# A change to a kernel

A Trainium2 kernel in Tile. Each change is traced through the code before it is run; then its result is given, and at the end why.

## The inputs

From the reference program:

~~~python
D_MODEL = 1024
BATCH = 1
SEQ = 2048
DEPTH = 1
DEC_BATCH = 1
DEC_SEQ = 64
PAST_LEN = 4096
CHUNK = 64
QBLK = 128
SB_HEADS = 8
SB_HEAD_DIM = 128
SB_WIDTH = SB_HEADS * SB_HEAD_DIM
POOL_WINDOWS = (2, 4, 8, 16)
POOL_GROUPS = len(POOL_WINDOWS)
POOL_WIDTH = D_MODEL
POOL_GROUP_DIM = POOL_WIDTH // POOL_GROUPS
POOL_BUF = max(POOL_WINDOWS) - 1
IN_COLS = 4 * SB_WIDTH + 2 * POOL_WIDTH + 2 * D_MODEL
EPS = 1e-6
kernel_name = "stickbreak_pool_gated_hybrid_step"
_drawn_inputs = setup_inputs
def setup_inputs(seed: int = 0) -> dict:
    key = jax.random.key(seed)
    ks = jax.random.split(key, 13)
    f = jnp.float32
    nrm = lambda k, s, sc: jax.random.normal(k, s, f) * sc
    return {
        "x_prompt": nrm(ks[0], (BATCH, SEQ, D_MODEL), 1.0),
        "x_sample": nrm(ks[1], (DEC_BATCH, DEC_SEQ, D_MODEL), 1.0),
        "cache_k": nrm(ks[2], (DEPTH, DEC_BATCH, PAST_LEN, SB_HEADS, SB_HEAD_DIM), 1.0),
        "cache_v": nrm(ks[3], (DEPTH, DEC_BATCH, PAST_LEN, SB_HEADS, SB_HEAD_DIM), 1.0),
        "state_pool": nrm(ks[4], (DEPTH, DEC_BATCH, POOL_BUF, POOL_WIDTH), 1.0),
        "norm_g": 1.0 + nrm(ks[5], (DEPTH, D_MODEL), 0.05),
        "w_in": nrm(ks[6], (DEPTH, D_MODEL, IN_COLS), D_MODEL ** -0.5),
        "w_pool": nrm(ks[7], (DEPTH, POOL_GROUPS, POOL_GROUP_DIM, POOL_GROUP_DIM), POOL_GROUP_DIM ** -0.5),
        "pool_scale": 1.0 + nrm(ks[8], (DEPTH, POOL_WIDTH), 0.1),
        "w_br_a": nrm(ks[9], (DEPTH, SB_WIDTH, D_MODEL), SB_WIDTH ** -0.5),
        "w_br_b": nrm(ks[10], (DEPTH, POOL_WIDTH, D_MODEL), POOL_WIDTH ** -0.5),
        "w_out": nrm(ks[11], (DEPTH, D_MODEL, D_MODEL), D_MODEL ** -0.5),
        "final_g": 1.0 + nrm(ks[12], (D_MODEL,), 0.05),
    }
def setup_inputs(seed=0):
    import zlib
    import numpy as np
    out = dict(_drawn_inputs(seed))
    spreads = {}
    factors = {'cache_k': 5.235}
    for name, (base, spread) in spreads.items():
        noise = np.random.default_rng([zlib.crc32(name.encode()), seed]).standard_normal(out[name].shape)
        drawn = base * np.exp(spread * noise) if base else spread * noise
        out[name] = __import__('jax').numpy.asarray(drawn.astype(out[name].dtype))
    for name, factor in factors.items():
        out[name] = (out[name] * factor).astype(out[name].dtype)
    return out
~~~

## The kernel

This version passes the check below. Parts that the changes do not touch are left out, as marked.

~~~python
from contextlib import ExitStack
import concourse.bass as bass
import concourse.tile as tile
from concourse import bass_utils, mybir
from concourse.masks import make_identity
from concourse._compat import with_exitstack
F32 = mybir.dt.float32
F32R = mybir.dt.float32r
AF = mybir.ActivationFunctionType
ALU = mybir.AluOpType
PSUM = bass.MemoryType.PSUM
DRAM = bass.MemoryType.DRAM
P = 128
D = 1024
KT = D // P
H = 8
DH = 128
SEQ = 2048
DEC = 64
PAST = 4096
RA = SEQ // 2 + DEC
RB = SEQ // 2
R = SEQ + DEC
WINDOWS = (2, 4, 8, 16)
BUF = 15
EPS = 1e-6
SCALE = DH ** -0.5
NEG = -1e30
OFF_Q, OFF_K, OFF_V, OFF_GA, OFF_U, OFF_GB, OFF_M = (i * 1024 for i in range(7))
GROUPS_A = ((0, 512), (512, 256), (768, 320))
GROUPS_B = ((0, 512), (512, 512))
FINE_A = ((0, 256), (256, 256), (512, 256), (768, 320))
FINE_B = ((0, 256), (256, 256), (512, 256), (768, 256))
NR = 352
WFORMS = ("b11", "b21", "t2", "t1", "t3", "b22", "t4")
# ... lines 36 to 42 left out
):
    nc = tc.nc
    E = mybir.EngineType
# ... lines 46 to 51 left out
    dram = ctx.enter_context(tc.tile_pool(name="dram", bufs=1, space=DRAM))
    aT_d = dram.tile([D, R], F32, name="aT_d")
    bT_d = dram.tile([D, R], F32, name="bT_d")
    gb_d = dram.tile([D, R], F32, name="gb_d")
    sm_d = dram.tile([2 * D, R], F32, name="sm_d")
    mp_d = dram.tile([D, R], F32, name="mp_d")
    m_d = dram.tile([D, R], F32, name="m_d")
    tw_d = dram.tile([3, 4, D // 2, D // 2], F32, name="tw_d")
    const = ctx.enter_context(tc.tile_pool(name="const", bufs=1))
    ident = const.tile([P, P], F32, name="ident")
    make_identity(nc, ident)
    identr = const.tile([P, P], F32R, name="identr")
    rstd = const.tile([P, 17], F32, name="rstd")
    def split(hi, lo, src, eng=None):
        if eng == "v":
            nc.vector.tensor_copy(hi, src)
        else:
            nc.scalar.copy(hi, src)
        (nc.gpsimd if eng == "g" else nc.vector).tensor_tensor(lo, src, hi.bitcast(F32), op=ALU.subtract)
    def rsqrt_of_mean(out, ss, tmp):
        v = tmp[0]
        nc.vector.tensor_scalar(v, ss, 1.0 / D, EPS, op0=ALU.mult, op1=ALU.add)
        nc.scalar.activation(tmp[1], v, AF.Sqrt)
        nc.vector.reciprocal(out, tmp[1])
        nc.vector.tensor_tensor(tmp[1], out, out, op=ALU.mult)
        nc.vector.tensor_tensor(tmp[1], tmp[1], v, op=ALU.mult)
        nc.vector.tensor_scalar(tmp[1], tmp[1], -0.5, 1.5, op0=ALU.mult, op1=ALU.add)
        nc.vector.tensor_tensor(out, out, tmp[1], op=ALU.mult)
    def row_tile(half, i):
        if half == 0 and i == 8:
            return xs, DEC
        r0 = half * 1024 + i * P
        return xp[r0:r0 + P], P
    clock = [0.0]
    waiting = []
    def mm_ns(n):
        return max(107.0, n * 0.4167)
    def defer(delay, fn):
        waiting.append((clock[0] + delay, fn))
    def settle(final=False):
        due = True
        while due:
            due = [w for w in waiting if final or w[0] <= clock[0]]
            for w in due:
                waiting.remove(w)
                clock[0] += w[1]() or 0.0
    def run(*gens):
        gens = [[g, t, 0.0] for g, t in gens if g is not None]
        while gens:
            g = min(gens, key=lambda x: x[2] / x[1])
            try:
                ns = next(g[0])
                g[2] += ns
                clock[0] += ns
            except StopIteration:
                gens.remove(g)
            settle()
    def chain(*gs):
        for g in gs:
            yield from g
    def take(gen, ns):
        t = 0.0
        while t < ns:
            try:
                d = next(gen)
            except StopIteration:
                return
            t += d
            yield d
    with ExitStack() as front:
        pool = front.enter_context(tc.tile_pool(name="front", bufs=1, side="left"))
        psum = front.enter_context(tc.tile_pool(name="fpsum", bufs=2, space=PSUM))
        sidex = ExitStack()
        side = sidex.enter_context(tc.tile_pool(name="side", bufs=1, side="right"))
        attx = ExitStack()
        attp = attx.enter_context(tc.tile_pool(name="attp", bufs=1, side="right"))
        def stage(name):
            return side.tile([P, 528], F32, name=name, tag="st", bufs=4)
        def outgoing(name):
            return pool.tile([P, 512], F32, name=name, tag="out", bufs=3)
        mask2 = side.tile([P, DEC], F32R, name="mask2")
        ident2 = side.tile([P, DEC], F32, name="ident2")
        pscale = side.tile([P, KT], F32, name="pscale")
        icnt = side.tile([P, 16], F32, name="icnt")
        hist = side.tile([P, KT, BUF], F32, name="hist")
        shist = side.tile([P, KT, BUF], F32, name="shist")
        ss = pool.tile([P, 17], F32, name="ss")
        sq = [pool.tile([P, 17], F32, name=f"sq{i}") for i in range(2)]
        nc.vector.memset(ss, 1.0)
        nc.scalar.activation(sq[0], ss, AF.Sqrt)
        hhi = pool.tile([P, KT, RA], F32R, name="hhi")
        hlo = pool.tile([P, KT, RA], F32R, name="hlo")
        def square_sum(c, b, m, xt):
            jk = attp.tile([P, 528], F32, name="jk", tag="be", bufs=8)
            acc = pool.tile([P, 1], F32, name="acc", tag="acc", bufs=4)
            nc.scalar.activation(jk[0:m, 0:512], xt[0:m, 0:512], AF.Square,
                                 accum_out=ss[0:m, c:c + 1] if b == 0 else acc[0:m])
            if b == 1:
                nc.vector.tensor_tensor(ss[0:m, c:c + 1], ss[0:m, c:c + 1], acc[0:m], op=ALU.add)
        def root(c0, n):
            rsqrt_of_mean(rstd[:, c0:c0 + n], ss[:, c0:c0 + n], [t[:, c0:c0 + n] for t in sq])
        def load_x(half, i, b, t):
            src, m = row_tile(half, i)
            nc.sync.dma_start(t[0:m, 0:512], src[:, b * 512:(b + 1) * 512])
            return m
        def gain_row():
            ones = side.tile([P, P], F32, name="ones", tag="sgs", bufs=2)
            nc.gpsimd.memset(ones[0:1], 1.0)
            row = attp.tile([P, 2, 512], F32, name="g_row", tag="v", bufs=4)
            nc.sync.dma_start(row[0:1], norm_g[0:1].rearrange("o (b c) -> o b c", b=2))
            return ones, row
        def spread_gain(ones, row):
            for b in range(2):
                gain0.append(psum.tile([P, 512], F32, name="att"))
                nc.tensor.matmul(gain0[b], ones[0:1], row[0:1, b], start=True, stop=True)
        def normalise(half, i, b, m, xt, gain):
            c = half * 9 + i
            x = xt[0:m, 0:512]
            nc.vector.scalar_tensor_tensor(x, x, rstd[0:m, c:c + 1], gain[b][0:m, 0:512],
                                           op0=ALU.mult, op1=ALU.mult)
        def turned_h(m, xt, name="tr"):
            tr = psum.tile([P, 512], F32, name=name)
            trv = tr.rearrange("p (j r) -> p j r", j=4)
            for j in range(4):
                nc.tensor.transpose(trv[:, j, 0:m], xt[0:m, j * P:(j + 1) * P], ident[0:m, 0:m])
            return trv[:, :, 0:m]
        def block_h(t, i, b, m):
            return t[:, b * 4:b * 4 + 4, i * P:i * P + m]
        def transposed_h(i, b, m, xt):
            split(block_h(hhi, i, b, m), block_h(hlo, i, b, m), turned_h(m, xt))
            return 436.0
        x0 = {}
        gain0 = []
        def rows0(i):
            return DEC if i == 8 else P
        def fetch_x0(i, bs=(0, 1)):
            for b in bs:
                if i < 4:
                    xt = attp.tile([P, 512], F32, name="xt", tag=("khi", "klo")[b], bufs=4)
                elif i < 6:
                    xt = attp.tile([P, 512], F32, name="xt", tag=("kraw", "vraw")[b], bufs=2)
                else:
                    if b == 0:
                        x0[i] = attp.tile([P, 2, 512], F32, name="xt2", tag="v", bufs=4)
                    xt = x0[i][:, b]
                load_x(0, i, b, xt)
                x0[i, b] = xt
        def squares_x0(i):
            for b in range(2):
                square_sum(i, b, rows0(i), x0[i, b])
        def normalise_x0(i):
            for b in range(2):
                normalise(0, i, b, rows0(i), x0[i, b], gain0)
        def stats1():
            for i in range(8):
                for b in range(2):
                    xt = stage("xs")
                    load_x(1, i, b, xt)
                    square_sum(9 + i, b, P, xt)
                yield 1.0
            root(9, 8)
        x1 = {}
        gain1 = []
        def fetch_x1(i):
            for b in range(2):
                x1[i, b] = attp.tile([P, 528], F32, name="xb", tag="be", bufs=8)
                load_x(1, i, b, x1[i, b])
        def ready_x1(i):
            for b in range(2):
                normalise(1, i, b, P, x1[i, b], gain1)
        def prepare_h1():
            for b in range(2):
                gain1.append(attp.tile([P, 513], F32, name="g_bc", tag="om", bufs=3))
                nc.sync.dma_start(gain1[b][:, 0:512], norm_g[0:1, b * 512:(b + 1) * 512].broadcast_to([P, 512]))
            for i in range(4):
                fetch_x1(i)
            ready_x1(0)
        def build_h1(i0, i1):
            for i in range(i0, i1):
                if i < 7:
                    ready_x1(i + 1)
                for b in range(2):
                    yield transposed_h(i, b, P, x1[i, b])
                if i < 4:
                    fetch_x1(i + 4)
        def raw_w(col, k, spare=False):
            if spare:
                raw = attp.tile([P, 513], F32, name="raws", tag="om", bufs=3)[:, 0:512].rearrange("p (k c) -> p k c", k=4)
            else:
                raw = pool.tile([P, 4, P], F32, name="raw", tag="raw", bufs=3)
            nc.sync.dma_start(raw, win[:, col:col + P].rearrange("(k p) c -> p k c", p=P)[:, k:k + 4, :])
            return raw
        def form_w(spare=False):
            if spare:
                return [attp.tile([P, KT, P], F32R, name=nm, tag="a", bufs=2) for nm in ("wqhi", "wqlo")]
            return [pool.tile([P, KT, P], F32R, name=nm, tag=nm, bufs=2) for nm in ("whi", "wlo")]
        def load_w(col, eng=None, spare=False):
            whi, wlo = form_w(spare)
            for k in range(0, KT, 4):
                split(whi[:, k:k + 4], wlo[:, k:k + 4], raw_w(col, k), eng)
            return whi, wlo
        def proj(groups, slabs, eng=None, ws=()):
            ws = list(ws) + [load_w(col, eng, n == 2) for n, (col, _) in enumerate(slabs) if n >= len(ws)]
            for g, (c0, n) in enumerate(groups):
                for (whi, wlo), (_, evac) in zip(ws, slabs):
                    ps = psum.tile([P, 512], F32, name="pj")
# ... lines 258 to 265 left out
        def groups_of(half):
            return GROUPS_A if half == 0 else GROUPS_B
        def slab_ns(half):
            return 24 * sum(mm_ns(n) for _, n in groups_of(half))
        def gate_evac(half, dst, row, silu):
            def evac(g, c0, n, ps):
                s = outgoing("sgm")
                nc.scalar.activation(s[:, 0:n], ps[:, 0:n], AF.Sigmoid)
                if silu:
                    nc.vector.tensor_tensor(s[:, 0:n], ps[:, 0:n], s[:, 0:n], op=ALU.mult)
                r0 = half * RA + c0
                nc.sync.dma_start(dst[row:row + P, r0:r0 + n], s[:, 0:n])
            return evac
        def merge_gate(half, c):
            return (OFF_M + c * P, gate_evac(half, sm_d, c * P, False))
        def branch_gate(half, c):
            return (OFF_GB + c * P, gate_evac(half, gb_d, c * P, True))
        def pool_group(half, gi):
# ... lines 284 to 286 left out
            wraw = pool.tile([P, 2, 256], F32, name="wraw", tag="raw", bufs=3)
            nc.sync.dma_start(wraw, w_pool[0, gi].rearrange("(k p) c -> p k c", p=P))
            wphi = side.tile([P, 2, 256], F32R, name="wphi")
            wplo = side.tile([P, 2, 256], F32R, name="wplo")
            split(wphi, wplo, wraw)
            def pooled(hi, lo, t0, n, ext, start):
                cur, width = ext, 1
                while width < w:
                    nxt = side.tile([P, 528], F32, name=f"s{2 * width}")
# ... lines 296 to 305 left out
                nc.vector.scalar_tensor_tensor(res, res, 1.0 / w, ext[:, BUF + b0:BUF + n],
                                               op0=ALU.mult, op1=ALU.subtract)
                split(hi[:, t0:t0 + n], lo[:, t0:t0 + n], cur[:, BUF:BUF + n])
            def evac_u(s):
                c = gi * 2 + s
                def evac(g, c0, n, ps):
                    hi = side.tile([P, 512], F32R, name="phi", tag="qhi", bufs=3)
                    lo = side.tile([P, 512], F32R, name="plo", tag="qlo", bufs=3)
# ... lines 314 to 316 left out
                    npr = min(n, 1024 - c0)
                    if g == 0 and half == 0:
                        nc.gpsimd.memset(ext[:, 0:BUF], 0.0)
                    else:
                        nc.vector.tensor_copy(ext[:, 0:BUF], hist[:, c, :])
                    nc.scalar.copy(ext[:, BUF:BUF + npr], ps[:, 0:npr])
                    nc.vector.tensor_copy(hist[:, c, :], ext[:, npr:npr + BUF])
                    if half == 1 and last:
                        defer(2500, lambda: tail_out(c, hist[:, c, :], pool_prompt))
                    if npr < n:
# ... lines 327 to 331 left out
                        pooled(hi, lo, npr, DEC, es, False)
                    pooled(hi, lo, 0, npr, ext, half == 0 and g == 0)
                    if s == 1:
                        for t in range(2):
                            row, r0 = (gi * 2 + t) * P, half * RA + c0
                            gates[t, g] = attp.tile([P, 528], F32, name="gbl", tag="be", bufs=8)
# ... lines 338 to 341 left out
            def mapped(g, c0, n, s):
                r0 = half * RA + c0
                c = gi * 2 + s
                pb = psum.tile([P, 512], F32, name="z")
# ... lines 346 to 357 left out
        def tail_out(c, src, dst):
            tr = psum.tile([P, 512], F32, name="tr")
            nc.tensor.transpose(tr[0:BUF, 0:P], src, ident)
            t = side.tile([P, P], F32, name="tl", tag="sgs", bufs=2)
            nc.scalar.copy(t[0:BUF], tr[0:BUF, 0:P])
            nc.sync.dma_start(dst[0, 0, :, c * P:(c + 1) * P], t[0:BUF])
            return 107.0
        def constants():
            nc.vector.tensor_copy(identr, ident)
            mtmp = side.tile([P, P], F32, name="mtmp", tag="sgs", bufs=2)
            nc.gpsimd.memset(mtmp, 0.0)
            nc.gpsimd.affine_select(out=mtmp, in_=mtmp, compare_op=ALU.is_gt, fill=NEG, base=0,
                                    pattern=[[-1, P]], channel_multiplier=1)
            for src, dst in ((mtmp, mask2), (ident, ident2)):
                nc.vector.tensor_copy(dst[0:DEC], src[0:DEC, 0:DEC])
                nc.vector.tensor_copy(dst[DEC:P], src[DEC:P, DEC:P])
            for i in range(16):
                nc.gpsimd.memset(icnt[:, i:i + 1], 1.0 / (i + 1))
        def load_state():
# ... lines 377 to 381 left out
            def turned():
                tr = psum.tile([P, 512], F32, name="tr")
                for c in range(KT):
                    nc.tensor.transpose(tr[:, c * 16:c * 16 + BUF], sts[c // 4][0:BUF, c % 4 * P:(c % 4 + 1) * P],
                                        ident[0:BUF, 0:BUF])
                nc.vector.tensor_copy(shist, tr[:, 0:P].rearrange("p (c b) -> p c b", c=KT)[:, :, 0:BUF])
            defer(20000, turned)
        kvd = {}
        heads = {}
        turn = [0]
        sq_d = [dram.tile([P, DEC], F32, name=f"sq_d{i}") for i in range(H)]
        sg_d = [dram.tile([P, DEC], F32, name=f"sg_d{i}") for i in range(H)]
        sk_d = [dram.tile([P, DEC], F32, name=f"sk_d{i}") for i in range(H)]
        sv_d = [dram.tile([DEC, P], F32, name=f"sv_d{i}") for i in range(H)]
        def kchunk():
            return (attp.tile([P, 512], F32R, name="khi", tag="khi", bufs=4),
                    attp.tile([P, 512], F32R, name="klo", tag="klo", bufs=4))
        def vchunk():
            t = attp.tile([P, 2, 512], F32R, name="v", tag="v", bufs=4)
            return t[:, 0], t[:, 1]
        def natural(src, rows, dst):
            tr = psum.tile([P, 512], F32, name="tr")
            nt = (rows + P - 1) // P
            m = min(rows, P)
            for j in range(nt):
                nc.tensor.transpose(tr[0:m, j * P:(j + 1) * P], src[:, j * m:(j + 1) * m], ident)
            nat = outgoing("nat")
            nc.scalar.copy(nat[0:m, 0:nt * P], tr[0:m, 0:nt * P])
            for t in dst:
                nc.sync.dma_start(t.rearrange("(j p) d -> p j d", p=m),
                                    nat[0:m, 0:nt * P].rearrange("p (j d) -> p j d", d=P))
            return nat
        def later_rows(src, dst):
            def rows():
                natural(src, DEC, dst)
                return 107.0
            defer(2500, rows)
        def head_proj(half, hd, fine=False, ws=()):
# ... lines 420 to 423 left out
            def staged(g, c0, n, ps):
                st = stage("kst")
                nc.scalar.copy(st[:, 0:n], ps[:, 0:n])
                return st, min(n, 1024 - c0), c0 // 512, c0 % 512
            def spill(kind, c, o, src):
                if half == 0:
                    if o == 0:
                        kvd[kind, hd, c] = dram.tile([P, 512], F32, name=f"{kind}d{hd}_{c}")
                    n = src.shape[-1]
                    nc.sync.dma_start(kvd[kind, hd, c][:, o:o + n], src)
            def evac_k(g, c0, n, ps):
                st, npr, c, o = staged(g, c0, n, ps)
                if o == 0:
                    out["k"][c0h + c] = kchunk()
                khi, klo = out["k"][c0h + c]
                split(khi[:, o:o + npr], klo[:, o:o + npr], st[:, 0:npr], "v")
                spill("k", c, o, st[:, 0:npr])
                if npr < n:
                    nc.sync.dma_start(sk_d[hd], st[:, npr:n])
                def rows():
                    r0 = half * 1024 + c0
                    natural(st[:, 0:npr], npr, [kp[r0:r0 + npr, hd, :]])
                    if npr < n:
                        later_rows(st[:, npr:n], [ksm[:, hd, :]])
                    return npr * 0.85
                defer(6500 if fine else 2500, rows)
            def evac_v(g, c0, n, ps):
                st, npr, c, o = staged(g, c0, n, ps)
                if o == 0:
                    out["v"][c0h + c] = vchunk()
                vhi, vlo = out["v"][c0h + c]
                def rows():
                    r0 = half * 1024 + c0
                    nat = natural(st[:, 0:npr], npr, [vp[r0:r0 + npr, hd, :]])
                    split(vhi[:, o:o + npr], vlo[:, o:o + npr], nat[:, 0:npr], "v")
                    spill("v", c, o, nat[:, 0:npr])
                    if npr < n:
                        later_rows(st[:, npr:n], [vsm[:, hd, :], sv_d[hd]])
                    return npr * 0.85
                defer(6500 if fine else 2500, rows)
            def evac_q(g, c0, n, ps):
                npr = min(n, 1024 - c0)
                blk, b0 = c0h + c0 // 512, c0 % 512
                if b0 == 0:
                    out["q"][blk] = (side.tile([P, 512], F32R, name="qhi", tag="qhi", bufs=3),
                                     side.tile([P, 512], F32R, name="qlo", tag="qlo", bufs=3))
                qhi, qlo = out["q"][blk]
                split(qhi[:, b0:b0 + npr], qlo[:, b0:b0 + npr], ps[:, 0:npr])
                if npr < n:
                    t = side.tile([P, P], F32, name="qsm", tag="sgs", bufs=2)
                    nc.scalar.copy(t[:, 0:DEC], ps[:, npr:n])
                    nc.sync.dma_start(sq_d[hd], t[:, 0:DEC])
            def evac_g(g, c0, n, ps):
                npr = min(n, 1024 - c0)
                blk, b0 = c0h + c0 // 512, c0 % 512
                if b0 == 0:
                    turn[0] += 1
                    out["g"][blk] = side.tile([P, 528], F32, name="sga", tag=f"s{2 << turn[0] % 4}")
# ... lines 482 to 484 left out
                if npr < n:
                    t = side.tile([P, P], F32, name="gsm", tag="sgs", bufs=2)
                    nc.scalar.activation(t[:, 0:DEC], ps[:, npr:n], AF.Sigmoid)
                    nc.vector.tensor_tensor(t[:, 0:DEC], ps[:, npr:n], t[:, 0:DEC], op=ALU.mult)
                    nc.sync.dma_start(sg_d[hd], t[:, 0:DEC])
            if fine:
                yield from proj(FINE_B if half else FINE_A,
                                [(OFF_K + col, evac_k), (OFF_V + col, evac_v), (OFF_Q + col, evac_q)], None if half else "g", ws)
            else:
                yield from proj(groups, [(OFF_K + col, evac_k)])
# ... lines 495 to 498 left out
        def strictly_causal(t, fill):
            nc.gpsimd.affine_select(out=t, in_=t, compare_op=ALU.is_gt, fill=fill, base=0,
                                    pattern=[[-1, P]], channel_multiplier=1)
        def complements(carry):
            om = attp.tile([P, 513], F32, name="om", tag="om", bufs=3)
            if carry is None:
                nc.gpsimd.memset(om[:, 512:513], 1.0)
            else:
                nc.gpsimd.tensor_copy(om[:, 512:513], carry)
            return om
        def weights_of_block(z, off, om, diag=False, be=None, ahead=None):
            if be is None:
                be = attp.tile([P, 528], F32, name="be", tag="be", bufs=8)
            nc.scalar.activation(om[:, off:512], z[:, off:512], AF.Sigmoid, scale=-SCALE)
            nc.scalar.activation(be[:, off:512], z[:, off:512], AF.Sigmoid, scale=SCALE)
            if diag:
                strictly_causal(om[:, 384:512], 1.0)
                strictly_causal(be[:, 384:512], 0.0)
            if ahead is not None:
                ahead()
            rev = om[:, off:513][:, ::-1]
            nc.vector.tensor_tensor_scan(rev, rev, rev, 1.0, op0=ALU.mult, op1=ALU.bypass)
            nxt = attp.tile([P, 1], F32, name="carry", tag="carry", bufs=10)
# ... lines 522 to 524 left out
        def split_weights():
            t = attp.tile([P, 2, 512], F32R, name="a", tag="a", bufs=2)
            return t[:, 0], t[:, 1]
        class Stream:
            def __init__(self, half):
                self.half = half
                self.units = [(hd, qb, c, i) for hd in range(H) for qb in (2 * half + 1, 2 * half)
                              for c in range(qb, -1, -1) for i in range(4)]
                self.n = 0
                self.be = {}
                self.carry = {}
                self.split = {}
                self.om = None
            def head_ns(self, hd):
                return sum((3 * mm_ns(P * (i + 1)) + (4 - i) * 109 + 3 * mm_ns(P * (4 - i)) if c == qb else 1732.0)
                           + self.lead(n) for n, (h_, qb, c, i) in enumerate(self.units) if h_ == hd)
            def lead(self, n):
                return 1500.0 if n < 4 else 0.0
            def complements(self, n):
                _, qb, c, i = self.units[n]
                return complements(None if c == qb else self.carry[i])
            def prepare(self, n):
                self.om = self.complements(n) if n < len(self.units) else None
            def scores(self, n):
                hd, qb, c, i = self.units[n]
                out = heads[self.half, hd]
                diag = c == qb
                for cc in range(2 * self.half - 1, -1, -1):
                    if cc in out["k"]:
                        continue
                    for kind, chunk in (("k", kchunk), ("v", vchunk)):
                        raw = attp.tile([P, 512], F32, name=f"{kind}back", tag=f"{kind}raw", bufs=2)
                        nc.sync.dma_start(raw, kvd[kind, hd, cc])
                        out[kind][cc] = chunk()
                        split(*out[kind][cc], raw)
                khi, klo = out["k"][c]
                qhi, qlo = out["q"][qb]
                m = P * (i + 1) if diag else 512
                off = 512 - m
                z = psum.tile([P, 512], F32, name="z")
# ... lines 565 to 572 left out
            def transposes(self, n):
                hd, qb, c, j = self.units[n]
                i0 = j if c == qb else 0
                tr = psum.tile([P, 512], F32, name="tr")
                for i in range(i0, 4):
                    be, off = self.be[hd, qb, c, i]
                    nc.tensor.transpose(tr[:, i * P:(i + 1) * P], be[:, off + j * P:off + (j + 1) * P], ident)
                ahi, alo = self.split[n] = split_weights()
                s = slice(i0 * P, 512)
                split(ahi[:, s], alo[:, s], tr[:, s])
                return 109.0 * (4 - i0)
            def products(self, n):
                hd, qb, c, j = self.units[n]
                vhi, vlo = heads[self.half, hd]["v"][c]
                ahi, alo = self.split.pop(n)
                first, last = c == qb and j == 0, c == 0 and j == 3
                if first:
                    self.acc = psum.tile([P, 512], F32, name="att")
                s = slice(j * P if c == qb else 0, 512)
                js = slice(j * P, (j + 1) * P)
                nc.tensor.matmul(self.acc[:, s], vhi[:, js], ahi[:, s], start=first, stop=False)
                nc.tensor.matmul(self.acc[:, s], vlo[:, js], ahi[:, s], start=False, stop=False)
                nc.tensor.matmul(self.acc[:, s], vhi[:, js], alo[:, s], start=False, stop=last)
                if last:
                    o = outgoing("ao")
# ... lines 598 to 602 left out
            def steps(self, hd):
                end = len(self.units)
                while self.n < end + 5 and (hd is None or (self.n < end and self.units[self.n][0] == hd)):
                    n = self.n
                    self.n += 1
                    if n < end:
                        yield self.scores(n)
                    if 0 <= n - 4 < end:
                        yield self.transposes(n - 4)
                    if 0 <= n - 5 < end:
                        yield self.products(n - 5)
        def sample_stream():
            units = [(hp, c) for hp in range(H // 2) for c in range(PAST // 512, -1, -1)]
            NEW = PAST // 512
            st = {}
            qs, gs, accs, carry = {}, {}, {}, {}
            def keys(n):
                hp, c = units[n]
                hs = slice(2 * hp, 2 * hp + 2)
                ks = [kchunk(), kchunk()]
                if c == NEW:
                    t = attp.tile([P, 2, 2, DEC], F32, name="sin", bufs=1)
# ... lines 625 to 627 left out
                    gs[hp] = attp.tile([P, 2, DEC], F32, name="sgin", bufs=2)
                    for hh in range(2):
                        nc.sync.dma_start(gs[hp][:, hh, :], sg_d[2 * hp + hh])
                    q2 = [attp.tile([P, 2, P], F32R, name=nm, bufs=1) for nm in ("q2", "q2h")]
                    nc.gpsimd.memset(q2[1].bitcast(F32), 0.0)
                    for hh in range(2):
                        cs = slice(hh * DEC, (hh + 1) * DEC)
                        cl = slice(P - DEC - hh * DEC, P - hh * DEC)
                        split(q2[0][:, hh, cs], q2[0][:, hh, cl], t[:, 0, hh, :], "v")
                        nc.vector.tensor_copy(q2[1][:, hh, cs], t[:, 0, hh, :])
                        split(ks[hh][0][:, 0:DEC], ks[hh][1][:, 0:DEC], t[:, 1, hh, :], "v")
                    qs[hp] = q2
                    st[n] = ks
# ... lines 641 to 643 left out
                for e in range(2):
                    raw = attp.tile([P, 2, 2 * P], F32, name="kraw", bufs=2)
                    r0 = c * 512 + e * 256
                    nc.sync.dma_start(raw, ck[r0:r0 + 256, hs, :].rearrange("(j p) h d -> p j (h d)", p=P))
                    raws.append(raw)
                for hh in range(2):
                    tr = psum.tile([P, 512], F32, name="tr")
                    for j in range(4):
                        nc.tensor.transpose(tr[:, j * P:(j + 1) * P], raws[j // 2][:, j % 2, hh * P:(hh + 1) * P],
                                            ident)
                    split(ks[hh][0], ks[hh][1], tr)
                    yield 436.0
                st[n] = ks
            def scores(n):
# ... lines 658 to 664 left out
                be = attp.tile([P, 528], F32, name="be", tag="be", bufs=8)
                for hh in range(2):
                    khi, klo = ks[hh]
                    z = psum.tile([P, 512], F32, name="z")
# ... lines 669 to 674 left out
                    nc.vector.tensor_tensor(be[own, off:512], z[own, off:512], be[own, off:512], op=ALU.add)
                be, carry[0] = weights_of_block(be, off, complements(None if new else carry[0]), be=be)
                vs = []
                for e in range(1 if new else 2):
                    raw = attp.tile([P, 2, 2 * P], F32, name="vraw", bufs=2)
                    v = attp.tile([P, 2, 2, 2, P], F32R, name="v2", tag="v", bufs=4)
                    rv = raw.rearrange("p j (h d) -> p j h d", h=2)
                    if new:
                        for hh in range(2):
                            nc.sync.dma_start(raw[0:DEC, 0, hh * P:(hh + 1) * P], sv_d[2 * hp + hh])
                        split(v[0:DEC, 0, :, 0, :], v[0:DEC, 0, :, 1, :], rv[0:DEC, 0])
                    else:
                        r0 = c * 512 + e * 256
                        nc.sync.dma_start(raw, cv[r0:r0 + 256, hs, :].rearrange("(j p) h d -> p j (h d)", p=P))
                        split(v[:, :, :, 0, :], v[:, :, :, 1, :], rv)
                    vs.append(v)
                st[n] = (be, off, vs)
                return 4 * mm_ns(m) + (107 if new else 0)
            def transposes(n):
# ... lines 694 to 697 left out
                tr = psum.tile([P, 512], F32, name="tr")
                for j in range(nt):
                    nc.tensor.transpose(tr[0:m, j * P:(j + 1) * P], be[:, off + j * m:off + (j + 1) * m], ident)
                a = attp.tile([P, 4, 2, 2, DEC], F32R, name="a2", tag="a", bufs=2)
                split(a[0:m, 0:nt, :, 0, :], a[0:m, 0:nt, :, 1, :],
                      tr[0:m, 0:nt * P].rearrange("p (j h q) -> p j h q", j=nt, h=2))
                st[n] = (a, vs, m, nt)
                return nt * 109.0
            def products(n):
                hp, c = units[n]
                a, vs, m, nt = st.pop(n)
                if c == NEW:
                    accs[0] = psum.tile([P, 512], F32, name="att")
                acc = accs[0]
                for j in range(nt):
                    for hh in range(2):
                        nc.tensor.matmul(acc[:, hh * 256:(hh + 1) * 256],
                                         a[0:m, j, hh].rearrange("p s q -> p (s q)"),
                                         vs[j // 2][0:m, j % 2, hh].rearrange("p s d -> p (s d)"),
                                         start=c == NEW and hh == 0, stop=c == 0 and j == nt - 1 and hh == 1)
                if c == 0:
                    parts = []
                    for hh in range(2):
                        o = side.tile([P, P], F32, name="as", tag="sgs", bufs=2)
# ... lines 722 to 724 left out
                    def done():
                        tr = psum.tile([P, 512], F32, name="tr")
                        for hh in range(2):
                            nc.tensor.matmul(tr[:, hh * DEC:(hh + 1) * DEC], parts[hh], ident2, start=True, stop=True)
                        o2 = outgoing("as2")
                        nc.vector.tensor_tensor(o2[:, 0:P], tr[:, 0:P], gs[hp].rearrange("p h q -> p (h q)"),
                                                op=ALU.mult)
                        for hh in range(2):
                            k = 2 * hp + hh
                            nc.sync.dma_start(aT_d[k * P:(k + 1) * P, 1024:RA], o2[:, hh * DEC:(hh + 1) * DEC])
                        return 109.0
# ... lines 736 to 747 left out
        SAMPLE_NS = 32 * 3070.0 + 4 * 1500.0
        def heads_phase(half, first):
            att = Stream(half)
            pns = 4 * slab_ns(half)
            run((first, pns))
            for hd in range(H - 1):
                run((att.steps(hd), att.head_ns(hd)), (head_proj(half, hd + 1), pns),
                    (stats1(), 8.0) if half == 0 and hd == 2 else (None, 0))
                if half == 0 and hd == 2:
                    load_state()
            settle(True)
            return chain(att.steps(H - 1), att.steps(None)), att.head_ns(H - 1) + 6000.0
        fine_ns = 3 * 24 * mm_ns(256)
        with tc.manual_schedule(engines={E.Activation, E.DVE, E.SP}):
            ws = [form_w(), form_w(), form_w(True)]
            raws = {}
            def raw0(n, k):
                raws[n, k] = raw_w((OFF_K, OFF_V, OFF_Q)[n], k, 2 * n + k // 4 > 2)
            def split0(n, k):
                split(*(t[:, k:k + 4] for t in ws[n]), raws.pop((n, k)), "g")
            fetch_x0(0, (0,))
            row = gain_row()
# ... lines 770 to 780 left out
            def turns(i, name="tr"):
                return [turned_h(rows0(i), x0[i, b], name) for b in range(2)]
            def hi(i, b, tr):
                nc.scalar.copy(block_h(hhi, i, b, rows0(i)), tr)
            def lo(i, b, tr):
                nc.vector.tensor_tensor(block_h(hlo, i, b, rows0(i)), tr, block_h(hhi, i, b, rows0(i)).bitcast(F32),
                                        op=ALU.subtract)
            def turn_x0(i, name="tr"):
                for b, tr in enumerate(turns(i, name)):
                    hi(i, b, tr)
                    lo(i, b, tr)
                clock[0] += 872.0
# ... lines 793 to 812 left out
            def go(n):
                run((take(first, n * 6 * mm_ns(256) - 1.0), 1.0))
# ... lines 815 to 867 left out
        wright = ctx.enter_context(tc.tile_pool(name="wright", bufs=1, side="right"))
        rform = ctx.enter_context(tc.tile_pool(name="rform", bufs=1, side="right"))
        wpool = {nm: wright for nm in WFORMS[:4]}
        weights = (w_br_a[0], w_br_b[0], w_out[0])
        def kept_tile(name):
            return rform.tile([P, 2, NR], F32, name=name, tag="kept", bufs=4)
        def differences(t):
            return ((0, t["b11"], t["b12"], t["b11"]), (2, t["b12"], t["b22"], t["b12"]),
                    (1, t["b22"], t["b22"], t["b11"]), (3, t["b21"], t["b21"], t["b22"]))
        def weight_sums(i):
            for k in range(4):
                t = {}
                for nm, r, c in (("b11", 0, 0), ("b12", 0, 1), ("b22", 1, 1), ("b21", 1, 0)):
                    t[nm] = kept_tile("ws").rearrange("p a b -> p (a b)")[:, 0:512]
                    nc.gpsimd.dma_start(t[nm], weights[i][r * 512 + k * P:r * 512 + (k + 1) * P, c * 512:(c + 1) * 512])
                for j, out, x, y in differences(t):
                    nc.gpsimd.tensor_tensor(out, x, y, op=ALU.subtract)
                    nc.gpsimd.dma_start(tw_d[i, j, k * P:(k + 1) * P, :], out)
                yield 1.0
        def sums_step(i, k):
            t = {}
            for h in range(2):
                r = h * 512 + k * P
                raw = wright.tile([P, 2, 512], F32, name="wraw", bufs=2)
                nc.sync.dma_start(raw, weights[i][r:r + P, :].rearrange("p (j c) -> p j c", j=2))
                for j in range(2):
                    t[f"b{h + 1}{j + 1}"] = raw[:, j]
            def compute():
                for j, out, x, y in differences(t):
                    nc.vector.tensor_tensor(out, x, y, op=ALU.subtract)
                    nc.gpsimd.dma_start(tw_d[i, j, k * P:(k + 1) * P, :], out)
            return compute
        def pinned(ins, pin):
            if pin:
                tc.keep_in_program_order(ins)
        def form_half(i, nm, k, pin=False):
# ... lines 904 to 908 left out
            raw = wright.tile([P, 2, 512], F32, name="wraw", bufs=2)
            pinned(nc.sync.dma_start(raw, src[k * P:(k + 2) * P].rearrange("(k p) c -> p k c", p=P)), pin)
            def halves():
                if k == 0:
                    wf[i, nm] = [wpool[nm].tile([P, 4, 512], F32R, name=f"{nm}{part}") for part in ("hi", "lo")]
                hi, lo = (t[:, k:k + 2] for t in wf[i, nm])
                pinned(nc.scalar.copy(hi, raw), pin)
                pinned(nc.vector.tensor_tensor(lo, raw, hi.bitcast(F32), op=ALU.subtract), pin)
            return halves
        def forms(i, nms, pin=False):
            todo = [(nm, k) for nm in nms for k in (0, 2)]
            ahead = [form_half(i, *h, pin) for h in todo[:2]]
            yield 1.0
            for n in range(len(todo)):
                ahead.pop(0)()
                if n + 2 < len(todo):
                    ahead.append(form_half(i, *todo[n + 2], pin))
                yield 1.0
        def row_form():
            return [rform.tile([P, 4, NR], F32R, name=nm, bufs=2) for nm in ("rhi", "rlo")]
        wf, rf = {}, {}
        def before_closing():
            yield from weight_sums(0)
            yield from weight_sums(1)
            for p in range(2):
                hi, lo = rf[p] = row_form()
                for k in (0, 2):
                    raw = wright.tile([P, 2, 512], F32, name="wraw", bufs=2)
                    src = aT_d[p * 512 + k * P:p * 512 + (k + 2) * P, 0:NR].rearrange("(k p) r -> p k r", p=P)
                    nc.sync.dma_start(raw[:, :, 0:NR], src)
                    split(hi[:, k:k + 2], lo[:, k:k + 2], raw[:, :, 0:NR])
                    yield 1.0
            yield from forms(0, ("b11", "b21", "t1", "t2"), True)
# ... lines 942 to 944 left out
    wleft = ctx.enter_context(tc.tile_pool(name="wleft", bufs=1, side="left"))
    wpool.update((nm, wleft) for nm in WFORMS[4:])
    def product(ps, stat, mov, first, cols, rows):
        for k in range(4):
            nc.tensor.matmul(ps, stat[0][:, k, cols], mov[0][:, k, rows], start=first and k == 0, stop=False,
                             skip_group_check=True)
            nc.tensor.matmul(ps, stat[0][:, k, cols], mov[1][:, k, rows], start=False, stop=False,
                             skip_group_check=True)
            nc.tensor.matmul(ps, stat[1][:, k, cols], mov[0][:, k, rows], start=False, stop=k == 3,
                             skip_group_check=True)
    bpsum = ctx.enter_context(tc.tile_pool(name="bpsum", bufs=2, space=PSUM))
    ahead = {}
    def kept(ps, name):
        t = kept_tile(name)
        if len(ps.shape) == 2:
            t = t.rearrange("p a b -> p (a b)")[0:ps.shape[0], 0:ps.shape[1]]
        nc.scalar.copy(t, ps)
        return t
    pairs = [(half * RA + i * P, half * 1024 + i * P) for half in range(2) for i in range(0, 8, 2)]
    merged, of, s12, s34 = {}, {}, {}, {}
    def fetch(n, halves=(0, 1)):
        r0 = pairs[n][0]
        for h in halves:
            t = pool.tile([P, 4, 256], F32, name=("mt", "mb")[h], bufs=1 + h)
            merged.setdefault(n, {})[h] = t
            nc.sync.dma_start(t, m_d[h * 512:(h + 1) * 512, r0:r0 + 256].rearrange("(k p) r -> p k r", p=P))
    def residual(src, m):
        xt = pool.tile([P, D], F32, name="xo", bufs=4)
        nc.sync.dma_start(xt[0:m], src)
        return xt
    def residuals(n):
        r = pairs[n][1]
        return [residual(xp[r + i * P:r + (i + 1) * P], P) for i in range(2)]
    def blocks(n):
        top, bot = merged[n][0], merged[n][1]
        return top[:, :, 0:P], bot[:, :, 0:P], top[:, :, P:], bot[:, :, P:]
    def group(n, names, srcs):
        hi, lo = (t.rearrange("p a b -> p (a b)")[:, 0:len(names) * 512].rearrange("p (j k c) -> p j k c", k=4, c=P)
                  for t in row_form())
        for j, (nm, src) in enumerate(zip(names, srcs)):
            split(hi[:, j], lo[:, j], src)
            of[n, nm] = (hi[:, j], lo[:, j])
    def out_a(n):
        r11, r12, r21, r22 = blocks(n)
        group(n, ("a11", "a12"), (r11, r12))
    def sum_tile(name):
        t = gates.tile([P, 2, NR], F32, name=name, tag="mp", bufs=3)
        return t.rearrange("p a b -> p (a b)")[:, 0:512].rearrange("p (k c) -> p k c", k=4)
    def kept_block(name):
        return kept_tile(name).rearrange("p a b -> p (a b)")[:, 0:512].rearrange("p (k c) -> p k c", k=4)
    def out_sums(n, spare):
        r11, r12, r21, r22 = blocks(n)
        s12[n] = sum_tile("s1"), spare("s2")
        nc.vector.tensor_tensor(s12[n][0], r21, r22, op=ALU.add)
        nc.vector.tensor_tensor(s12[n][1], s12[n][0], r11, op=ALU.subtract)
    def out_his(n):
        t = [x.rearrange("p a b -> p (a b)")[:, 0:1024].rearrange("p (j k c) -> p j k c", k=4, c=P) for x in row_form()]
        for j, (nm, src) in enumerate(zip(("s2", "s1"), s12[n][::-1])):
            nc.scalar.copy(t[0][:, j], src)
            of[n, nm] = (t[0][:, j], t[1][:, j])
    def out_los(n):
        r11, r12, r21, r22 = blocks(n)
        s1, s2 = s12.pop(n)
        for nm, src in (("s2", s2), ("s1", s1)):
            nc.vector.tensor_tensor(of[n, nm][1], src, of[n, nm][0].bitcast(F32), op=ALU.subtract)
        s34[n] = [kept_block(nm) for nm in ("s3", "s4")]
        nc.vector.tensor_tensor(s34[n][0], r11, r21, op=ALU.subtract)
        nc.vector.tensor_tensor(s34[n][1], r12, s2, op=ALU.subtract)
    def out_b(n):
        out_sums(n, sum_tile)
        out_his(n)
        out_los(n)
    def out_c(n):
        group(n, ("s3", "s4"), s34.pop(n))
    def out_d(n):
        t = wright.tile([P, 2, 512], F32R, name="a22", tag="wraw", bufs=2)
        of[n, "a22"] = [t[:, j].rearrange("p (k c) -> p k c", k=4) for j in range(2)]
        split(*of[n, "a22"], blocks(n)[3])
    with tc.manual_schedule(engines={E.PE, E.DVE, E.Activation, E.SP}):
        gates = ctx.enter_context(tc.tile_pool(name="gates", bufs=1, side="left"))
        rowx = ExitStack()
        rowp = rowx.enter_context(tc.tile_pool(name="rowp", bufs=1, side="left"))
        order = [(i, t, p) for i in range(2) for t in range(3) for p in range(7)]
        leave = [(i, t, a, 4 * b + 2 * cc) for i in range(2) for t in range(3)
                 for a, b in ((0, 0), (1, 1), (0, 1), (1, 0)) for cc in range(2)]
        raws, sgs_, mps, x1, x2, x5, xs_, ys_ = {}, {}, {}, {}, {}, {}, {}, {}
        def load_rows(s, nm):
            i, t, _ = order[s]
            src = (aT_d, bT_d)[i]
            a, b = int(nm[1]) - 1, int(nm[2]) - 1
            raws[nm] = rowp.tile([P, 4, NR], F32, name=nm)
            r0 = (2 * t + a) * NR
            nc.sync.dma_start(raws[nm], src[b * 512:(b + 1) * 512, r0:r0 + NR].rearrange("(k p) r -> p k r", p=P))
        def sum3():
            raws["s3"] = rowp.tile([P, 4, NR], F32, name="s3")
            nc.vector.tensor_tensor(raws["s3"], raws["r11"], raws["r21"], op=ALU.subtract)
        def sum12():
            nc.vector.tensor_tensor(raws["r21"], raws["r21"], raws["r22"], op=ALU.add)
            nc.vector.tensor_tensor(raws["r11"], raws["r21"], raws["r11"], op=ALU.subtract)
        def sum4():
            nc.vector.tensor_tensor(raws["r12"], raws["r12"], raws["r11"], op=ALU.subtract)
        def make(s):
            if s < len(order):
                rf[s] = row_form()
                split(rf[s][0], rf[s][1], raws[("r11", "r12", "r11", "r21", "s3", "r12", "r22")[order[s][2]]])
        def where(n):
            i, t, a, c = leave[n]
            return i, c, slice((2 * t + a) * NR, (2 * t + a + 1) * NR)
        def load_gate(n):
            if n < len(leave):
                i, c, rs = where(n)
                sgs_[n] = gates.tile([P, 2, NR], F32, name="sg", bufs=5)
                r0 = i * D + c * P
                nc.sync.dma_start(sgs_[n], sm_d[r0:r0 + 2 * P, rs].rearrange("(j p) r -> p j r", p=P))
        def load_other(n):
            if n < len(leave) and leave[n][0]:
                i, c, rs = where(n)
                mps[n] = gates.tile([P, 2, NR], F32, name="mp", bufs=3)
                nc.sync.dma_start(mps[n], mp_d[c * P:(c + 2) * P, rs].rearrange("(j p) r -> p j r", p=P))
# ... lines 1064 to 1073 left out
            def leaves():
                if i:
                    nc.vector.tensor_tensor(sg, sg, mps.pop(n), op=ALU.add)
                nc.gpsimd.dma_start((mp_d, m_d)[i][c * P:(c + 2) * P, rs].rearrange("(j p) r -> p j r", p=P), sg)
                load_other(n + 2)
                load_gate(n + 3)
# ... lines 1080 to 1083 left out
        for i, base, nms, at in ((0, 2, WFORMS[4:], [5, 6, 7, 8, 9, 10]),
                                 (1, 28, WFORMS, [30 + (8 * h) // 5 for h in range(14)]),
                                 (2, 70, WFORMS, [71 + h for h in range(10)] + [85, 86, 87, 88])):
# ... lines 1087 to 1090 left out
        def weights_at(h):
            if h - 2 in sums_at:
                pending.pop()()
            for w in when.get(h, ()):
                if w is not None:
                    wnext[0] = forms(*w)
                next(wnext[0])
            if h in sums_at:
                pending.append(sums_step(2, sums_at[h]))
# ... lines 1100 to 1108 left out
        for s, (i, t, p) in enumerate(order):
            r = rf.pop(s)
            more = s - p + 7 < len(order)
            for cc in range(2):
                if p == 0:
                    xs_[cc] = bpsum.tile([P, 2, 512], F32, name="x")
                elif p in (1, 3):
                    ys_[cc] = bpsum.tile([P, 2, 512], F32, name="y")
# ... lines 1117 to 1154 left out
                if not more and (p, cc) == (4, 1):
                    rowx.close()
                    pool = ctx.enter_context(tc.tile_pool(name="back", bufs=1, side="left"))
# ... lines 1158 to 1166 left out
        def norm_sums(i):
            xt, m, _ = done[i]
            for b in range(2):
                jk = pool.tile([P, 512], F32, name="bjk")
                nc.scalar.activation(jk[0:m], xt[0:m, b * 512:(b + 1) * 512], AF.Square,
                                     accum_out=acc[b][0:m, i:i + 1])
        def norm_root(n=2, m=P):
            nc.vector.tensor_tensor(acc[0][0:m, 0:n], acc[0][0:m, 0:n], acc[1][0:m, 0:n], op=ALU.add)
            nc.vector.tensor_scalar(acc[2][0:m, 0:n], acc[0][0:m, 0:n], 1.0 / D, EPS, op0=ALU.mult, op1=ALU.add)
            nc.scalar.activation(acc[3][0:m, 0:n], acc[2][0:m, 0:n], AF.Sqrt)
# ... lines 1177 to 1190 left out
        def join(xt, bs, ps, other):
            if other is None:
                nc.vector.tensor_tensor(xt[:, bs], ps, xt[:, bs], op=ALU.add)
                return
            nc.vector.tensor_tensor(other, ps, other, op=ALU.add)
            if n:
                nc.vector.tensor_tensor(xt[:, bs], xt[:, bs], other, op=ALU.add)
            else:
                late.append((xt, bs, other))
        def add_late():
            while late:
                xt, bs, other = late.pop(0)
                nc.vector.tensor_tensor(xt[:, bs], xt[:, bs], other, op=ALU.add)
        late = []
        def accumulator(nm):
            return bpsum.tile([P, 2, 512], F32, name=nm)[:, 0]
        for n, (_, r) in enumerate(pairs):
# ... lines 1208 to 1229 left out
            else:
                tail = [pool.tile([P, 4, 256], F32, name=nm, bufs=b) for nm, b in (("mt", 1), ("mb", 2))]
# ... lines 1232 to 1241 left out
            if n == 0:
# ... lines 1243 to 1246 left out
                acc = [pool.tile([P, 2], F32, name=f"acc{i}") for i in range(5)]
                for b in range(2):
                    t = gates.tile([P, 2, NR], F32, name="fg_bc", tag="sg", bufs=5)
# ... lines 1250 to 1298 left out
_INS = ['x_prompt', 'x_sample', 'cache_k', 'cache_v', 'state_pool', 'norm_g', 'w_in', 'w_pool',
        'pool_scale', 'w_br_a', 'w_br_b', 'w_out', 'final_g']
_OUTS = [((1, SEQ, D), 'float32'), ((1, DEC, D), 'float32'),
         ((1, 1, SEQ, H, DH), 'float32'), ((1, 1, SEQ, H, DH), 'float32'), ((1, 1, BUF, D), 'float32'),
         ((1, 1, DEC, H, DH), 'float32'), ((1, 1, DEC, H, DH), 'float32'), ((1, 1, BUF, D), 'float32')]
def kernel(**inputs):
# ... lines 1305 to 1311 left out
    for name in _INS:
        a = _np.ascontiguousarray(inputs[name])
        arrays[f"in_{name}_dram"] = a
        args.append(nc.dram_tensor(f"in_{name}_dram", a.shape, _mybir.dt.from_np(a.dtype), kind="ExternalInput").ap())
    for i, (shape, dtype) in enumerate(_OUTS):
        dt = _mybir.dt.from_np(_np.dtype(dtype))
        args.append(nc.dram_tensor(f"out_{i}_dram", shape, dt, kind="ExternalOutput").ap())
# ... lines 1319 to 1324 left out
~~~

## The check

Each version is built for the chip and then run in the instruction-level simulator with its race detector on. The run must end, and the outputs must be finite and agree with the reference within bounds. A version can fail by a data race, a semaphore race, a deadlock, NaN or inf, wrong values, a read of memory that it has not written, or a refusal by the build. The simulator fills memory that was never written with NaN and refuses most reads of bytes that still belong to an earlier tile. Tile gives a tile its slot at its first write; tiles of one tag take their slots in the order in which the code first writes them, while other ready work may be reordered; a deadlock over slots is found when the kernel is built.

## Change 1, to the kernel above

~~~diff
--- before.py
+++ after.py
@@ -549,14 +549,18 @@
                 hd, qb, c, i = self.units[n]
                 out = heads[self.half, hd]
                 diag = c == qb
-                for cc in range(2 * self.half - 1, -1, -1):
-                    if cc in out["k"]:
-                        continue
-                    for kind, chunk in (("k", kchunk), ("v", vchunk)):
-                        raw = attp.tile([P, 512], F32, name=f"{kind}back", tag=f"{kind}raw", bufs=2)
-                        nc.sync.dma_start(raw, kvd[kind, hd, cc])
-                        out[kind][cc] = chunk()
-                        split(*out[kind][cc], raw)
+                if c == 2 * self.half + 1 and i == 0:
+                    self.back = {}
+                    for cc in range(2 * self.half - 1, -1, -1):
+                        for kind, chunk in (("k", kchunk), ("v", vchunk)):
+                            raw = attp.tile([P, 512], F32, name=f"{kind}back", tag=f"{kind}raw", bufs=2)
+                            nc.sync.dma_start(raw, kvd[kind, hd, cc])
+                            self.back[kind, cc] = raw
+                            out[kind][cc] = chunk()
+                if i % 2 == 0 and c - 1 < 2 * self.half:
+                    kind = "kv"[i // 2]
+                    if (kind, c - 1) in self.back:
+                        split(*out[kind][c - 1], self.back.pop((kind, c - 1)))
                 khi, klo = out["k"][c]
                 qhi, qlo = out["q"][qb]
                 m = P * (i + 1) if diag else 512
~~~

### Trace

1. Hunks, in order.
   - (a) The fetch loop in `Stream.scores` moves under `if c == 2 * self.half + 1 and i == 0:`, with `self.back = {}` set there. It loses the `if cc in out["k"]: continue` test. It touches `kraw`/`vraw` (2 slots each), `kvd`, and `out["k"]`/`out["v"]`.
   - (b) `self.back[kind, cc] = raw` is stored and `chunk()` is called, but the `split` is removed from here.
   - (c) A new `if i % 2 == 0 and c - 1 < 2 * self.half:` splits one tile per visit. It touches `khi`/`klo` (4 slots each), `v` (4 slots), and ACT and DVE work.

2. Half 0. The units of a head run qb=1: c=1,0; then qb=0: c=0. The first unit has c=1, i=0, so `back` becomes `{}`, and `range(-1, -1, -1)` is empty. At c=0 the key `("k", -1)` is absent, so nothing is split. `self.back` exists before its first lookup. Half 0 behaves as before.

3. Half 1, indices. The units are qb=3: c=3,2,1,0 (units 0-15), then qb=2: c=2,1,0 (units 16-27). Unit 0 fetches k1, v1, k0, v0: two tiles in `kraw` and two in `vraw`. Unit 4 (c=2, i=0) splits k1, unit 6 splits v1, unit 8 (c=1, i=0) splits k0, and unit 10 splits v0. At c=3, `2 < 2` is false. At units 16, 18, 20 and 22 the keys are already popped.

4. Are the split tiles written before they are read? k1 is read from unit 8 and written at unit 4. k0 is read from unit 12 and written at unit 8. The v tiles are read by `products`, five steps behind the scores. Every write precedes its read in code order, so there is no read of unwritten bytes.

5. Do the raw tiles fit? Two per tag per head are read by units 4-10, and the next head's fetch comes after unit 27. Both slots of each tag are free by then. Shapes and operands of `split` are unchanged. The old membership test was false for cc=1,0 at a head's first unit, provided `head_proj` fills only its own half's chunks (its opening lines are left out).

6. Slots of `khi`. A tile takes its slot at the first write, so `chunk()` at unit 0 reserves nothing. First writes now come at unit 4 (k1) and unit 8 (k0). The old code made both at unit 0. What else first-writes `khi` between those points? `heads_phase` interleaves `att.steps(hd)` with `head_proj(half, hd + 1)`, whose `evac_k` does `out["k"][c0h + c] = kchunk()` and a split when `o == 0`. GROUPS_B is (0,512),(512,512), so it does this twice, giving k2' and k3' of the next head.

7. Where do k2' and k3' fall? `run` advances whichever generator has the smaller elapsed/total. For the projection, `mm_ns(512)` is 213.35, a slab is 24*2*213.35 = 10241, and `pns` is 40963. K is the first slab printed: `yield from proj(groups, [(OFF_K + col, evac_k)])`. Group 0 ends at 5120 (fraction 0.125) and group 1 at 10241 (0.25). Part of `proj` is left out; its evacuations belong with these matmul groups.

8. The attention side, head 1 or later. A diagonal block costs 1762 + 1090 + 1762 = 4614, so `head_ns` is 2*4614 + 20*1732 = 43868. The steps actually yielded in units 0-3 are scores of about 321+321+480+640 = 1762, plus the previous head's trailing transposes 4*436 = 1744 and products 4*640 = 2560. The total is 6066, so unit 4 starts at 0.138. Units 4-7 add scores 2560, transposes 1090 and products 640+640+480+321 = 2081, giving 11797. Unit 8 starts at 0.269. The return of `scores` is partly left out; three matmuls are taken, as in `head_ns`.

9. The code order of first writes on `khi` is therefore k2' (0.125), k1 (0.138), k3' (0.25), k0 (0.269). k2 and k3 of the current head were written during the previous head. A small shift could swap k2' with k1 without effect; what matters is that k3' precedes k0.

10. Count the four slots in such a head. k2 and k3 hold two, and k2' and k1 take the other two, the previous head's k1 and k0 being finished. k3 is read only in units 0-3, so its slot is freed and goes to k3'. Now k2, k1, k2' and k3' hold all four. k0 must wait for one to be released.

11. Which release can come? k2 is read again by `scores` in units 16-19 (qb=2, c=2). k1 is read again in units 20-23. k2' and k3' are read by the next head. So the earliest release follows unit 19.

12. Can units 16-19 run before k0 exists, since ready work may be reordered? Unit 12 is qb=3, c=0, and its `z = psum.tile([P, 512], F32, name="z")` is first written by score matmuls with k0 as operand. Tiles of tag `z` are first written in code order, so the z of unit 16 cannot be written before the z of unit 12. k0 waits for unit 19, unit 19 waits for unit 12, and unit 12 waits for k0. The cycle closes. `klo` repeats it.

13. Does the same argument condemn the old order? There k1 and k0 are written at unit 0, then k2' takes k3's slot and k3' waits for unit 19. Units 0-19 of the current head need nothing from k3'. Its evacuation first copies `ps` into `st`, which releases the `pj` bank, so attention goes on and k3' gets k2's slot. The wait ends, and the passing order is consistent with four slots.

14. Tag `v`. v1 is written at unit 6 and v0 at unit 10. The next head's v2' comes after the V slab's first group (fraction about 0.375) plus the 2500 delay. Unit 10 starts at about 11797 + 2*1716 = 15229, or 0.35. So v0 precedes v2', and this tag keeps a workable order.

15. Head 0 of half 1 has `lead` of 6000 in its total of 49868. If the lead is also yielded, unit 8 starts near 12853/49868 = 0.258; without it, near 0.137. Head 0 may escape, but heads 1 to 6 each run with a following `head_proj` and the margin of step 8.

16. Weighing. Indices, raw buffers and write-before-read all hold. The fault is that a late first write of k0 lets the next head's k3' take the fourth slot, and the only releases lie behind k0's own readers. This is met when the kernel is built. The remaining doubt is the exact placement in the unseen part of `proj`, with a margin of about 0.02 of a head. The forecast is a deadlock over the `khi`/`klo` slots.

Verdict before the run: it deadlocks (chance of passing: 14 in 100).

### Result

The version deadlocked.

~~~text
DeadlockException: Deadlock detected!
Tile vback_15720 (needed by I-15721, InstDMACopy from kernel.py::557) is waiting for a slot of tag 'vraw' of pool 'attp' (bufs=2); all of that tag's slots are held by vback_14688, vback_14695.
Tile kback_14691 (needed by I-14692, InstDMACopy from kernel.py::557) is waiting for a slot of tag 'kraw' of pool 'attp' (bufs=2); all of that tag's slots are held by kback_13708, kback_14684.
Tile khi_13710 (needed by I-13982, InstTensorCopy from kernel.py::69) is waiting for a slot of tag 'khi' (without tag= or offset=, a tile's tag is its name) of pool 'attp' (bufs=4); all of that tag's slots are held by khi_13211, khi_13703, khi_13805, khi_13923.
Tile whi_14514 (needed by I-14518, InstTensorCopy from kernel.py::69) is waiting for a slot of tag 'whi' (without tag= or offset=, a tile's tag is its name) of pool 'front' (bufs=2); all of that tag's slots are held by whi_13962, whi_14236.
Tile raw_14721 (needed by I-14722, InstDMACopy from kernel.py::242) is waiting for a slot of tag 'raw' (without tag= or offset=, a tile's tag is its name) of pool 'front' (bufs=3); all of that tag's slots are held by raw_14516, raw_14520, raw_14717.
Tile om_14187 (needed by I-14188, InstTensorCopy from kernel.py::507) is waiting for a slot of tag 'om' (without tag= or offset=, a tile's tag is its name) of pool 'attp' (bufs=3); all of that tag's slots are held by om_14086, om_14127, om_14157.
If the tiles on a line above must be live at the same time, raise bufs= for their tag or give some of them another tag.
  line 1323, in kernel: with _tile.TileContext(nc) as tc:
~~~

## Trying a fix

Step 10 found it, with steps 11 and 12: I-13982 is the split that first writes k0, khi_13710, while khi_13211 (k2), khi_13703 (k1), khi_13805 (k2') and khi_13923 (k3') hold all four slots. The new `if i % 2 == 0` schedule places k0 too late.

~~~diff
--- before.py
+++ after.py
@@ -558,8 +558,8 @@
                             self.back[kind, cc] = raw
                             out[kind][cc] = chunk()
-                if i % 2 == 0 and c - 1 < 2 * self.half:
-                    kind = "kv"[i // 2]
-                    if (kind, c - 1) in self.back:
-                        split(*out[kind][c - 1], self.back.pop((kind, c - 1)))
+                if c == 2 * self.half + 1:
+                    kind, cc = "kv"[i // 2], 2 * self.half - 1 - i % 2
+                    if (kind, cc) in self.back:
+                        split(*out[kind][cc], self.back.pop((kind, cc)))
                 khi, klo = out["k"][c]
                 qhi, qlo = out["q"][qb]
~~~

The splits stay one per unit, now k1, k0, v1, v0 at units 0 to 3. Unit 1 starts near 1397/43868 = 0.03, well before k2' at 0.125, so the passing order k1, k0, k2', k3' returns. Raw tiles still number two per tag, and every split precedes its readers. The remaining risk is the unseen work beside the last head, which could take a `khi` or `v` slot between units 0 and 3; it looks small. Chance of passing: 85 in 100.

The patched version passed the check.

The run confirms that the earlier splits clear the deadlock; the patched version was not run on a chip. The run does not show that the v splits had to move, since no run moved the k splits alone. The patch cures the fault for the check and keeps the separate fetch and one split per unit. It gives up spreading the splits over the c=2 and c=1 blocks. The forecast's 1397 rests on the left-out returns of `scores` and `products`.

## Why change 1 failed

The rules come from the section on the check: a tile takes its slot at its first write, not at `chunk()`, and tiles of one tag are first written in code order. Before the change, both old-half K tiles were split at the head's first unit, ahead of the next head's chunks from `evac_k`. That order left only next-head tiles waiting for the current head's reads, and nothing in the current head needed those tiles.

On a chip. The build stops while the instructions are being ordered, so no program exists and nothing reaches a chip.

The trace in hindsight. The verdict before the run was right and by the right cause; steps 9 to 12 decided it.

Step 14 miscounts: "11797 + 2*1716 = 15229, or 0.35". Unit 8 carries the short product of unit 3, so it costs 640 + 436 + 321 = 1397. Unit 9 costs 1716, and unit 10 starts at 14910, or 0.340. That is still before 0.375.

Steps 7, 8 and 14 rested on left-out lines of `proj`, `head_proj`, `scores` and `products`. The ids bear out that both next-head chunks are created before k0's first write. Step 12 used tag `z`, which the message does not list: its lines are waits for slots, and the z of unit 12 waits for its operand k0. The `om` line is a further wait beside it. The message does not name the head that sticks first, which step 15 left open. The patched version passes with k1 and k0 split at units 0 and 1, so putting both at unit 0 was not needed.

To carry over. When a change moves a tile's first write past first writes of other tiles of the same tag, list the tag's first writes in their new code order. Check that the slot each tile waits for can be released without work that needs the waiting tile.
